# A change to a kernel

A Trainium2 kernel in raw Bass. Each change is traced through the code before it is run; then its result is given, and at the end why.

## The inputs

From the reference program:

~~~python
D_MODEL = 1024
BATCH = 1
SEQ = 256
DEPTH = 2
N_MIXERS = 4
ALPHA = (2 * DEPTH) ** 0.25
BETA = (8 * DEPTH) ** -0.25
LN_EPS = 1e-5
ML_HEADS = 4
ML_DV = D_MODEL // ML_HEADS
ML_DK = ML_DV // 2
ML_CHUNK = 64
ML_IN = 2 * ML_HEADS * ML_DK + 2 * D_MODEL + 4 * ML_HEADS
GLA_HEADS = 4
GLA_DK = D_MODEL // 2 // GLA_HEADS
GLA_DV = D_MODEL // GLA_HEADS
GLA_RANK = 16
GLA_TAU = 16.0
GLA_CHUNK = 32
GLA_IN = 2 * GLA_HEADS * GLA_DK + 2 * D_MODEL + 2 * GLA_RANK
LRU_WIDTH = D_MODEL
LRU_BLOCKS = 4
LRU_BW = LRU_WIDTH // LRU_BLOCKS
CONV_WIDTH = 4
LRU_C = 8.0
LRU_IN = 2 * LRU_WIDTH
MLA_HEADS = 8
MLA_NOPE = 128
MLA_ROPE = 64
MLA_DV = 128
MLA_Q_RANK = 384
MLA_KV_RANK = 256
MLA_IN = MLA_Q_RANK + MLA_KV_RANK + MLA_ROPE
ROPE_THETA = 10000.0
Q_BLOCK = 128
N_EXPERTS = 16
EXPERT_FF = 1024
CAPACITY_FACTOR = 2
N_MLSTM = (DEPTH - 0 + N_MIXERS - 1) // N_MIXERS
N_GLA = (DEPTH - 1 + N_MIXERS - 1) // N_MIXERS
N_LRU = (DEPTH - 2 + N_MIXERS - 1) // N_MIXERS
HEAD_DIM = 64
def setup_inputs(seed=0):
    out = dict(first_inputs(seed))
    for name, value in second_inputs(seed + 1).items():
        if name != "x":
            out[name + "_2"] = value
    for name, value in third_inputs(seed + 2).items():
        if name != "x":
            out[name + "_3"] = value
    return out
def setup_inputs(seed=0):
    import zlib
    import numpy as np
    out = dict(_drawn_inputs(seed))
    spreads = {}
    factors = {'mlstm_norm_g': 3.41,
     'gla_norm_g': 3.893,
     'l0_norm_g_2': 4.005,
     'l0_nsa_gate_b_2': 5.298,
     'l0_cmp_pe_k_2': 8.0,
     'mem_norm_g_2': 8.0,
     'pool_scale_3': 2.822,
     'c_w_in_3': 5.794,
     'c_w_out_3': 5.714,
     'rel_bias_3': 8.0,
     'final_norm_3': 2.789}
    for name, (base, spread) in spreads.items():
        noise = np.random.default_rng([zlib.crc32(name.encode()), seed]).standard_normal(out[name].shape)
        drawn = base * np.exp(spread * noise) if base else spread * noise
        out[name] = jnp.asarray(drawn.astype(out[name].dtype))
    for name, factor in factors.items():
        out[name] = (out[name] * factor).astype(out[name].dtype)
    return out
~~~

## The kernel

This version passes the check below. Parts that the changes do not touch are left out, as marked.

~~~python
import math
from contextlib import ExitStack, contextmanager
import numpy as np
import concourse.bass as bass
from concourse import mybir
F32 = mybir.dt.float32
F32R = mybir.dt.float32r
I32 = mybir.dt.int32
ALU = mybir.AluOpType
ACT = mybir.ActivationFunctionType
AX = mybir.AxisListType.X
P = 128
T = 256
TT = T // P
D = 1024
DC = D // P
BANK = 512
# ... lines 18 to 21 left out
HIGHS = 2 * (SLOTS - RING)
LEAD = HIGHS - 1
# ... lines 24 to 91 left out
class Machine:
# ... lines 93 to 114 left out
        self.xT_r = self.place("xT_halves", [P, DC, 2, T], F32R, self.at["xT"])
# ... lines 116 to 121 left out
        self.ps = ctx.enter_context(nc.psum_tensor("accumulators", [P, 8, BANK], F32))
# ... lines 123 to 126 left out
        self.block = None
# ... lines 128 to 131 left out
        self.late = None
        self.slot_loaded = [ctx.enter_context(nc.semaphore(f"slot{i}_loaded")) for i in range(SLOTS)]
        self.used = ctx.enter_context(nc.semaphore("weights_used"))
# ... lines 135 to 163 left out
    def add_unit(self, stream, u, parts, sizes):
        slots = range(RING) if sizes else range(SLOTS)
        slot = min(slots, key=lambda i: (self.free_at[i], i))
        after = self.free_at[slot]
# ... lines 168 to 170 left out
        for size in sizes:
            q = min(range(HIGHS), key=lambda i: (self.high_free[i], i))
            home = RING + q // 2
            piece = Piece(len(self.pieces), stream, u, at, size, q, max(self.high_free[q], self.free_at[home]))
# ... lines 175 to 190 left out
        after = max(self.free_at[slot:slot + 2])
# ... lines 192 to 213 left out
    def highs(self, act, end):
        while self.highs_made < min(end, len(self.pieces)):
            p = self.pieces[self.highs_made]
            if p.start == 0:
                p.stream.wait_loaded(act, p.unit)
            if p.after > 0:
                act.wait_ge(self.used, p.after)
            act.copy(p.high(), p.raw()).then_inc(self.high_ready, 1)
            self.highs_made += 1
# ... lines 223 to 264 left out
    def stage(self, title, *names, joined=False):
        mine, other = self.sets[self.turn], self.sets[1 - self.turn]
        self.turn = 1 - self.turn
        assert len(names) <= SET
        self.stages += 1
        if not joined:
            self.close()
            self.block = self.region.enter_context(self.nc.Block(f"{title}_s{self.stages}", no_gpsimd_drain=True))
            self.xT_made = None
        else:
            self.entries += 4
        entries, before = self.entries, self.stages - 1
        @self.block.gpsimd
        def _(pool):
            if joined:
                pool.wait_ge(self.entered, entries)
            pool.sem_clear(range(other[0].num, other[-1].num + 1))
            pool.sem_inc(self.cleared, 1)
        if joined:
            @self.block.sync
            def _(sp):
                sp.wait_ge(self.cleared, before)
                sp.sem_inc(self.entered, 1)
            @self.block.tensor
            def _(pe):
                pe.wait_ge(self.cleared, before)
            @self.block.scalar
            def _(act):
                act.wait_ge(self.cleared, before)
                act.sem_inc(self.entered, 1)
            @self.block.vector
            def _(dve):
                dve.wait_ge(self.cleared, before)
                dve.sem_inc(self.entered, 1)
        yield self.block, {n: mine[i] for i, n in enumerate(names)}
# ... lines 300 to 310 left out
        self.n, self.stream, self.unit, self.start, self.size, self.buffer, self.after = n, stream, unit, start, size, buffer, after
# ... lines 312 to 319 left out
class Stream:
# ... lines 321 to 342 left out
    def wait_used(self, eng, u):
        eng.wait_ge(self.m.used, self.end[u])
    def piece(self, i):
        return self.pieces[0][0].n + i
# ... lines 347 to 402 left out
def three(pe, out, left, right, start, stop, **kw):
    for i, (a, b) in enumerate(PASSES):
        last = pe.matmul(out, left[a], right[b], start=(start and i == 0), stop=(stop and i == 2), **kw)
    return last
# ... lines 407 to 413 left out
def bview(ap, axis, n):
    u = ap.unsqueeze(axis)
    shape = list(u.shape)
    shape[axis] = n
    return u.to_broadcast(shape)
class RmsTail:
# ... lines 420 to 451 left out
    def residual(self, dve, s, acc, add, last, t, h):
# ... lines 453 to 457 left out
        dve.scalar_tensor_tensor(self.half(t, h), acc(t, h), by, self.half(t, h), ALU.mult, ALU.add).then_inc(s["residual"], 1)
    def warm_root(self, act, s):
        act.activation(self.warm, self.m.const("ones")[:, 0:1], ACT.Sqrt).then_inc(s["warmed"], 1)
    def scalar(self, act, s):
# ... lines 462 to 469 left out
        def high(t, c):
            act.wait_ge(s["turned"], (DC * t + c) // 2 + 1)
            act.activation(self.m.xT_r[:, c, 0, t * P:(t + 1) * P], self.turn(t, c), ACT.Copy, scale=gain[:, c:c + 1]).then_inc(s["scalar_moved"], 1)
# ... lines 473 to 498 left out
    def vector(self, dve, s, acc, add, last):
# ... lines 500 to 522 left out
        def low(t, c):
            dve.wait_ge(s["scalar_moved"], (DC * t + c) // 2 * 2 + 2)
            dve.scalar_tensor_tensor(self.m.xT_r[:, c, 1, t * P:(t + 1) * P], self.turn(t, c), gain[:, c:c + 1],
                                     self.m.xT_r[:, c, 0, t * P:(t + 1) * P].bitcast(F32), ALU.mult, ALU.subtract).then_inc(s["vector_moved"], 1)
# ... lines 527 to 551 left out
class LateTail(RmsTail):
# ... lines 553 to 555 left out
        self.rows_of = m.work[:, 2048:2304]
    def pair(self, c):
        bank = ((4, 5, 6, 7) if self.bank == 4 else (4, 5, 2, 3))[c // 2]
# ... lines 559 to 574 left out
    def spread(self, pe, spread):
# ... lines 576 to 579 left out
        last.then_inc(spread, 1)
        pe.sem_inc(m.entered, 1)
        m.late = None
    def moved(self, dve, spread, spread_moved):
        dve.wait_ge(spread, 1)
        dve.tensor_copy(self.rows_of, self.m.ps[:, 6, 0:T]).then_inc(spread_moved, 1)
        dve.wait_ge(spread_moved, 1)
    def scalar(self, act, s):
# ... lines 588 to 594 left out
        def high(c):
            act.wait_ge(s["turned"], c // 2 + 1)
            act.activation(self.m.xT_r[:, c, 0, :], self.pair(c), ACT.Copy, scale=gain[:, c:c + 1]).then_inc(s["scalar_moved"], 1)
# ... lines 598 to 620 left out
    def vector(self, dve, s, acc, add, last):
# ... lines 622 to 624 left out
        def low(c):
            dve.wait_ge(s["scalar_moved"], c // 2 * 2 + 2)
            dve.scalar_tensor_tensor(self.m.xT_r[:, c, 1, :], self.pair(c), gain[:, c:c + 1],
                                     self.m.xT_r[:, c, 0, :].bitcast(F32), ALU.mult, ALU.subtract).then_inc(s["vector_moved"], 1)
# ... lines 629 to 639 left out
        self.m.late = self
# ... lines 641 to 665 left out
class LnTail:
# ... lines 667 to 761 left out
    def normed(self, dve, s, residual):
# ... lines 763 to 765 left out
        def piece(t, h):
            residual(t, h).then_inc(s["residual"], 1)
# ... lines 768 to 810 left out
class Out:
    def __init__(self, m, stream, chunks, lhs, tail, bank=0, hidden=None):
        self.m, self.stream, self.chunks, self.lhs, self.tail, self.bank, self.hidden = m, stream, chunks, lhs, tail, bank, hidden
        tail.bank = (bank + 4) % 8
# ... lines 815 to 820 left out
    def product(self, pe, i, t, h, last=False):
# ... lines 822 to 847 left out
    def highs(self, act, i):
        self.m.highs(act, self.stream.piece(i))
# ... lines 850 to 855 left out
    def vector(self, dve, s, add=1.0):
# ... lines 857 to 860 left out
        self.m, self.stream, self.chunks, self.tail = m, stream, chunks, tail
# ... lines 862 to 915 left out
def mlstm(m, in_stream, out_stream, tail):
# ... lines 917 to 940 left out
    spread = m.ps[:, 5, :].rearrange("p (d t) -> p d t", d=2)
# ... lines 942 to 956 left out
    joined = JoinedOut(m, out_stream, DC, lambda c, t: [x[:, t * P:(t + 1) * P] for x in chunk(c)], tail)
    with m.stage("mlstm", *proj.names, *joined.names, "exp_in", "exp_out", "gates_ready", "rows_turned", "m_ready", "em_ready", "back_turned",
# ... lines 959 to 962 left out
        def _(sp):
# ... lines 964 to 966 left out
            joined.sync(sp, s, lambda eng: eng.wait_ge(s["sums_ready"], 2 * H))
        @block.tensor
        def _(pe):
# ... lines 970 to 1002 left out
            def sums(h, d):
# ... lines 1004 to 1008 left out
                else:
                    pe.wait_ge(s["scaled"], 2 * h + 2)
# ... lines 1011 to 1063 left out
        def _(act):
            def exponentials(h):
                act.wait_ge(s["limited"], 2 * h + 2)
                W = Wt[h % 2]
                act.activation(W[:, 0, 0, :], spread[:, 0, P:T], ACT.Exp, scale=-1.0, bias=cols[:, 0, h, 0, 0:1]).then_inc(s["exp_done"], 1)
                act.activation(W[:, 1, 2, :], spread[:, 1, 0:P], ACT.Exp, scale=-1.0, bias=cols[:, 0, h, 1, 1:2]).then_inc(s["exp_done"], 1)
# ... lines 1070 to 1073 left out
            def scale(h):
                act.wait_ge(s["factors"], 2 * h + 1)
                for t in range(TT):
                    act.activation(h_acc[h][:, t, :], out(t), ACT.Copy, scale=dc[h][:, 0, t:t + 1]).then_inc(s["scaled"], 1)
# ... lines 1078 to 1084 left out
            def between(u, k):
# ... lines 1086 to 1097 left out
                if at == (3, 0):
                    act.wait_ge(s["columns_turned"], 1)
                    for i in range(tiles):
                        _, turned_to, places = m.column_tile(i)
                        act.copy(places, turned_to).then_inc(s["columns_moved"], 1)
# ... lines 1103 to 1125 left out
        def _(dve):
# ... lines 1127 to 1152 left out
            def combine(h):
                acc = h_acc[h]
                dve.wait_ge(s["scaled"], 2 * h + 2)
# ... lines 1156 to 1163 left out
            def normal(h):
                dve.wait_ge(s["std_ready"], h + 1)
                link(dve.reciprocal(rstd[h], rstd[h]))
                for t in range(TT):
                    acc = h_acc[h][:, t, :]
                    link(dve.tensor_scalar(acc, acc, mv[h][:, 2 * t:2 * t + 1], rstd[h][:, t:t + 1], ALU.subtract, ALU.mult))
            def gate(h):
# ... lines 1171 to 1242 left out
def moe(m, stream, layer, tail, after_rows, under=None):
# ... lines 1244 to 1267 left out
    gate, up, down, turn = (bank_pair(k) for k in (0, 2, 4, 6))
# ... lines 1269 to 1275 left out
    with m.stage("moe", "max_ready", "exp_ready", "steps", "aff_ready", "aff_turned", "pos_ready", "pos_turned", "sel_ready", "selg_ready",
# ... lines 1277 to 1298 left out
        def _(pe):
# ... lines 1300 to 1360 left out
            for q in range(QUADS):
                for j in range(0, 3 * DC, 2):
# ... lines 1363 to 1393 left out
                    acc = (gate, up, down)[j // DC]
                    for c in range(4):
                        at = j % DC // 4 * 4 + c
                        for half in range(2):
                            for e in duo:
                                tokens = xin[:, at, q * P + e * CAP:q * P + (e + 1) * CAP] if j < 2 * DC else hT[:, at, e * CAP:(e + 1) * CAP]
                                last = pe.matmul(acc[e * CAP:(e + 1) * CAP, half * BANK:(half + 1) * BANK], tokens,
# ... lines 1401 to 1409 left out
        def _(act):
# ... lines 1411 to 1421 left out
            for t in range(TT):
                act.copy(m.x_permuted[:, t], m.x[:, t, :].rearrange("p (d c) -> p c d", c=DC)).then_inc(s["permuted"], 1)
            xin_first()
            xin_rest(0)
            for q in range(QUADS):
                stream.wait_used(act, STEP * (3 * q + 1) - 1)
                act.activation(sg, gate, ACT.Silu).then_inc(s["gate_done"], 1)
                if q == 0:
                    xin_rest(1)
                    act.wait_ge(s["scatter_turned"], 1)
                    act.copy(scatter[:, 2:4].rearrange("p q t -> p (q t)"), m.ps[:, 7, :]).then_inc(s["scatter_moved"], 1)
# ... lines 1433 to 1439 left out
                act.copy(out[:, 0:BANK], down[:, 0:BANK]).then_inc(s["scalar_half"], 1)
            tail.scalar(act, s)
            m.highs(act, stream_after(m, stream).piece(2))
        @block.vector
        def _(dve):
# ... lines 1445 to 1454 left out
            def chosen(t, e0, e1):
                link(dve.tensor_tensor(sel[:, t, e0:e1], bview(slot_no, 1, e1 - e0), bview(pos[:, t, e0:e1], 2, CAP), ALU.is_equal))
# ... lines 1457 to 1463 left out
            dve.tensor_tensor(aff, logits, bview(rmax, 2, E), ALU.subtract).then_inc(s["max_ready"], 1)
# ... lines 1465 to 1467 left out
            dve.tensor_tensor(aff, aff, bview(rsum, 2, E), ALU.mult).then_inc(s["aff_ready"], 1)
# ... lines 1469 to 1485 left out
            for t in range(TT):
                dve.tensor_tensor(selg[:, t], sel[:, t], bview(aff[:, t, :], 2, CAP), ALU.mult).then_inc(s["selg_ready"], 1)
# ... lines 1488 to 1514 left out
            m.lows(dve, stream_after(m, stream).piece(2))
# ... lines 1516 to 1521 left out
def gla(m, in_stream, out_stream, tail):
# ... lines 1523 to 1562 left out
    joined = JoinedOut(m, out_stream, DC, lambda c, t: [x[:, t * P:(t + 1) * P] for x in chunk(c)], tail)
    with m.stage("gla", *proj.names, *joined.names, "gate_w_scaled", "bias_ready", "gates_made", "sizes", "exp_out", "ln_out", "steps", "sums_ready",
# ... lines 1565 to 1567 left out
        def _(sp):
            in_stream.fill(sp, in_stream.n)
            joined.sync(sp, s, lambda eng: eng.wait_ge(s["out_ready"], H))
        @block.tensor
        def _(pe):
# ... lines 1573 to 1641 left out
            joined.tensor(pe, s, before, lambda: moved(3))
        @block.scalar
        def _(act):
# ... lines 1645 to 1669 left out
            def keep(h):
                act.wait_ge(s["out_ready"], h + 1)
                act.copy(h_acc[h], out).then_inc(s["kept"], 1)
# ... lines 1673 to 1712 left out
            for u in range(n):
                for k in range(4):
                    proj.highs(act, u, k)
# ... lines 1716 to 1719 left out
            joined.scalar(act, s)
        @block.vector
        def _(dve):
# ... lines 1723 to 1743 left out
            def weigh(h):
# ... lines 1745 to 1747 left out
                for d in range(2):
                    keep = m.const("keep_fwd" if d == 0 else "keep_bwd")
                    dve.scalar_tensor_tensor(Wf[h % 2][:, d, 0:2, :], scores(d)[:, 0:2, :], DK ** -0.5, bview(keep, 1, 2), ALU.mult, ALU.mult).then_inc(s["weights_ready"], 1)
# ... lines 1751 to 1759 left out
            def normal(h):
                dve.wait_ge(s["std_ready"], h + 1)
                link(dve.reciprocal(rstd[h], rstd[h]))
                for t in range(TT):
                    acc = h_acc[h][:, t, :]
                    link(dve.tensor_scalar(acc, acc, mv[h][:, 2 * t:2 * t + 1], rstd[h][:, t:t + 1], ALU.subtract, ALU.mult))
            def gate(h):
# ... lines 1767 to 1774 left out
            def between(u, k):
# ... lines 1776 to 1789 left out
                if at == (6, 0):
                    gate(0)
                    gate(1)
# ... lines 1793 to 1811 left out
            gate(2)
            gate(3)
            rest(2)
            rest(3)
            joined.vector(dve, s)
# ... lines 1817 to 1821 left out
def rms_turned(m, src, gain, rows, eps=1e-6):
    gcol = m.columns[gain]
    scaled = m.work[:, 0:2 * D].rearrange("p (t n) -> p t n", t=TT)
# ... lines 1825 to 1830 left out
    with m.stage("rms_turned", "row_steps", "rows_ready", "squares", "mean_ready", "std_ready", "scaled", "steps", "turned", "vector_moved",
                 "scalar_moved") as (block, s):
        @block.scalar
        def _(act):
# ... lines 1835 to 1840 left out
            act.activation(scaled[:, 1, :], src[:, 1, :], ACT.Copy, scale=ss[:, 1:2]).then_inc(s["scaled"], 1)
            for c in range(DC):
                act.wait_ge(s["turned"], c // 2 * 2 + 2)
                act.activation(m.xT_r[:, c, 0, :], half(c), ACT.Copy, scale=gcol[:, c:c + 1]).then_inc(s["scalar_moved"], 1)
        @block.vector
        def _(dve):
# ... lines 1847 to 1854 left out
            dve.tensor_scalar(scaled[:, 0, :], src[:, 0, :], ss[:, 0:1], None, ALU.mult).then_inc(s["steps"], 1)
            for c in range(DC):
                dve.wait_ge(s["scalar_moved"], c // 2 * 2 + 2)
                dve.scalar_tensor_tensor(m.xT_r[:, c, 1, :], half(c), gcol[:, c:c + 1], m.xT_r[:, c, 0, :].bitcast(F32), ALU.mult,
                                         ALU.subtract).then_inc(s["vector_moved"], 1)
        @block.tensor
        def _(pe):
            pe.wait_ge(s["steps"], 2)
            pe.wait_ge(s["scaled"], 1)
            for c in range(DC):
                for t in range(TT):
                    last = pe.transpose(half(c)[:, t * P:(t + 1) * P], scaled[:, t, c * P:(c + 1) * P], ident)
# ... lines 1867 to 1872 left out
class MemoryUnder:
    names = ("memory_loaded", "positions_loaded", "piece_loaded", "squares", "mean_ready", "root_ready", "scaled", "memory_turned", "memory_moved",
# ... lines 1875 to 1877 left out
    def __init__(self, m, a, rows, tiles):
# ... lines 1879 to 1885 left out
        self.late, self.early = w[:, 1024:2048], w[:, 5120:6144]
# ... lines 1887 to 1922 left out
    def tensor(self, pe, s, q, j):
# ... lines 1924 to 1928 left out
        if q == 0 and j in (18, 20):
            if j == 18:
                pe.wait_ge(s["scaled"], TT)
# ... lines 1932 to 1942 left out
        if q in (1, 2) and j in self.STEPS:
# ... lines 1944 to 1949 left out
            for c in range(2):
                x, first, last_one = memT[:, 2 * i + c, :], i == 0 and c == 0, i == 3 and c == 1
                for b in range(2):
                    pe.matmul(m.ps[:, 0, b * T:(b + 1) * T], w[:, c, b * P:(b + 1) * P], x, start=(first and b == 0), stop=last_one, skip_group_check=True)
                for t in range(TT):
                    last = pe.matmul(m.ps[:, 1, t * T:(t + 1) * T], x[:, t * P:(t + 1) * P], w[:, c, T:2 * T], start=(first and t == 0), stop=last_one,
                                     skip_group_check=True)
            last.then_inc(s["piece_used"], 1)
    def scalar(self, act, s, q):
# ... lines 1959 to 1970 left out
        if q in (1, 2):
            act.wait_ge(s["piece_used"], 4 * q)
            act.copy(self.early if q == 1 else self.late, m.ps[:, 0:2, :].rearrange("p b n -> p (b n)")).then_inc(s["kept"], 1)
        if q == 3:
# ... lines 1975 to 1978 left out
            act.copy(self.kept, self.late).then_inc(s["passed_on"], 1)
    def normed(self, dve, s):
# ... lines 1981 to 1985 left out
        for t in range(TT):
            dve.tensor_scalar(self.mem[:, t, :], self.mem[:, t, :], self.ss[:, t:t + 1], None, ALU.mult).then_inc(s["scaled"], 1)
# ... lines 1988 to 1996 left out
    def angles(self, dve, s):
# ... lines 1998 to 2006 left out
        for part in (TURN, TURN_LOW, TURN_LAST):
            link(dve.scalar_tensor_tensor(sin, k, -part, sin, ALU.mult, ALU.add))
# ... lines 2009 to 2014 left out
class Projection:
    SCALAR = ("plain", "silu", "turned", "half_silu", "row_silu", "row_sigmoid", "index", "head_rows", "low_rank")
    VECTOR = ("plain", "swapped", "paired", "index", "gates", "head_rows", "scaled")
# ... lines 2018 to 2031 left out
    def highs(self, act, u, k):
        self.m.highs(act, self.stream.at(u, 2 * k).n + 1 + LEAD)
    def lows(self, dve, u, k):
        self.m.lows(dve, self.stream.at(u, 2 * k).n + 1 + LEAD)
    def quarter(self, pe, s, u, k):
# ... lines 2037 to 2041 left out
        for c in (2 * k, 2 * k + 1):
# ... lines 2043 to 2047 left out
            x = [m.xT_r[:, c, k, :] for k in range(2)]
            def turned(i):
                return three(pe, self.block(u, i), [y[:, i * P:(i + 1) * P] for y in w], x, first and i % 2 == 0, last_one, skip_group_check=True)
            def plain(t, out, a, n, alone=True):
                return three(pe, out, [y[:, t * P:(t + 1) * P] for y in x], [y[:, a:a + n] for y in w], first and (alone or t == 0), last_one,
                             skip_group_check=True)
# ... lines 2054 to 2056 left out
            elif kind in ("gates", "low_rank"):
                last = three(pe, self.banks(u)[0:self.width(u), 0, 0:T], w, x, first, last_one)
# ... lines 2059 to 2073 left out
    def leave_scalar(self, act, s, u):
        kind, z = self.kinds[u], self.places[u]
        if kind in ("paired", "gates", "scaled"):
# ... lines 2077 to 2080 left out
        if kind == "swapped":
            act.copy(z.rearrange("p i t -> p (i t)"), flat).then_inc(s["raw"], 1)
        elif kind == "head_rows":
            act.copy(z[:, 0], banks[:, 0, :].rearrange("p (h n) -> p h n", h=2)).then_inc(s["scalar_freed"], 1)
        elif kind == "low_rank":
            act.copy(z, banks[0:self.width(u), 0, 0:T]).then_inc(s["scalar_freed"], 1)
        elif kind == "turned":
            act.copy(z.rearrange("p i t -> p (i t)"), flat).then_inc(s["scalar_freed"], 1)
        elif kind == "index":
            act.copy(z[0], banks[:, 0, 0:T]).then_inc(s["scalar_freed"], 1)
        elif kind == "plain":
            act.copy(z[:, 0, :], banks[:, 0, 0:self.width(u)]).then_inc(s["scalar_freed"], 1)
# ... lines 2093 to 2096 left out
        else:
            act.copy(z[:, 0:2, :].rearrange("p i t -> p (i t)"), banks[:, 0, :]).then_inc(s["scalar_freed"], 1)
            act.activation(z[:, 2:4, :].rearrange("p i t -> p (i t)"), banks[:, 1, :], ACT.Silu).then_inc(s["scalar_freed"], 1)
    def leave_vector(self, dve, s, u, link):
# ... lines 2101 to 2104 left out
        elif kind == "scaled":
            self.stream.wait_done(dve, u)
            dve.tensor_tensor(z, banks.rearrange("p b (i t) -> p (b i) t", i=2), bview(self.cos, 1, 4), ALU.mult).then_inc(s["vector_freed"], 1)
# ... lines 2108 to 2116 left out
        elif kind == "swapped":
            for h in range(2):
# ... lines 2119 to 2121 left out
                link(dve.tensor_tensor(t, turned, bview(self.sin[rows], 1, 2), ALU.mult))
                if h == 1:
                    dve.sem_inc(s["vector_freed"], 1)
                link(dve.tensor_tensor(zz, zz, bview(self.cos[rows], 1, 2), ALU.mult))
                link(dve.tensor_tensor(zz, zz, t, ALU.add))
            dve.sem_inc(s["rotated"], 1)
        elif kind == "paired":
# ... lines 2129 to 2132 left out
            c, sn = bview(self.cos, 1, 2), bview(self.sin, 1, 2)
# ... lines 2134 to 2141 left out
class Pair:
    def __init__(self, q, k, v, rows, gate, high, low, causal=True, out=((6, 384), (7, 384)), own=None, compressed=None):
        self.q, self.k, self.v, self.rows, self.gate, self.high, self.low = q, k, v, rows, gate, high, low
# ... lines 2145 to 2153 left out
class Heads:
# ... lines 2155 to 2180 left out
    def limit(self, dve, s, i, link):
# ... lines 2182 to 2187 left out
        if u.causal:
            link(dve.scalar_tensor_tensor(L, m.ps[:, 4:6, 0:n], -self.scale, bview(m.const("neg_rows"), 1, 2), ALU.mult, ALU.subtract))
# ... lines 2190 to 2218 left out
    def weigh(self, dve, s, i, link):
# ... lines 2220 to 2232 left out
        if u.compressed:
            dve.tensor_tensor(self.cs[p], self.cs[p], bview(sums[:, 0:2], 2, NCMP), ALU.mult).then_inc(s["weights"], 1)
# ... lines 2235 to 2255 left out
    def move_scalar(self, act, s, i):
        n = self.units[i].length()
        act.wait_ge(s["weights_turned"], i + 1)
        act.copy(self.PT[:, 1, 0:n], self.m.ps[:, 7, 0:n]).then_inc(s["scalar_turned"], 1)
    def answer(self, pe, s, i):
# ... lines 2261 to 2263 left out
        joined = u.rows[0] == u.rows[1]
        for t in range(TT):
            bank, col = u.out[t]
            for k in u.parts(t):
                a = u.at(t, k)
                for b in range(2):
                    last = pe.matmul(m.ps[u.rows[b], bank, col:col + P], u.v(b, k), self.PT[:, b, a * P:(a + 1) * P],
                                     start=(k == 0 and not (joined and b == 1)), stop=(k == u.parts(t)[-1] and not joined), skip_group_check=True)
            if joined:
                rows = slice(32 * t, 32 * t + NCMP)
                last = pe.matmul(m.ps[u.rows[0], bank, col:col + P], u.compressed[1][rows, :], self.ct[rows, :], start=False, stop=True,
                                 skip_group_check=True)
        last.then_inc(s["summed"], 1)
    def sums_out(self, u):
        rows = self.out_rows(u)
        (bank, col), (other, _) = u.out
        if other != bank:
            return self.m.ps[rows, bank:bank + 2, col:col + P]
        return self.m.ps[rows, bank, col:col + T].rearrange("p (t n) -> p t n", t=TT)
    def out_rows(self, u):
        return u.rows[0] if u.rows[0] == u.rows[1] else slice(None)
    def gate(self, dve, s, i):
        u = self.units[i]
        dve.wait_ge(s["summed"], i + 1)
        g = u.gate[self.out_rows(u)].rearrange("p (t n) -> p t n", t=TT)
        dve.tensor_tensor(g, self.sums_out(u), g, ALU.mult).then_inc(s["gated"], 1)
    def high(self, act, s, i):
# ... lines 2291 to 2293 left out
        act.copy(u.high[rows], u.gate[rows]).then_inc(s["high"], 1)
    def low(self, dve, s, i):
# ... lines 2296 to 2298 left out
        dve.tensor_tensor(u.low[rows], u.gate[rows], u.high[rows].bitcast(F32), ALU.subtract).then_inc(s["low"], 1)
# ... lines 2300 to 2313 left out
def even_layer(m, in_stream, out_stream, a, kvm, cos, sin, tiles_stored):
# ... lines 2315 to 2327 left out
    constant, hidden, keys = m.small[:, 74:75], m.small[:, 76:106], m.small[:, 108:123]
# ... lines 2329 to 2355 left out
    tail = RmsTail(m, w[:, 0:256], "l1_norm_g")
# ... lines 2357 to 2360 left out
    with m.stage("even", *proj.names, *heads.names, *tail.names, "pe_turned", "pe_moved", "hidden", "constant_ready", "hidden_ready", "made", "keys_ready",
# ... lines 2362 to 2370 left out
        def _(pe):
            def compress(k):
                for l in range(16 * k, 16 * k + 16):
                    for b in range(2):
                        rows = slice(b * HD, (b + 1) * HD)
                        pe.matmul(m.ps[rows, 7, 0:2 * NCMP].rearrange("p (g n) -> p g n", g=2), w1[rows, l, :],
                                  tokens[rows, :, l:l + 16 * NCMP - 15:16], start=(l == 0), stop=(l == 31), skip_group_check=True)
                        last = pe.matmul(m.ps[rows, 7, 32:33], w1[rows, l, :], pe_columns[rows, l:l + 1], start=False,
                                         stop=(l == 31), skip_group_check=True)
                if k == 1:
                    last.then_inc(s["hidden"], 1)
            def keys_made():
                pe.wait_ge(s["hidden_ready"], 1)
                for g in range(2):
                    pe.matmul(m.ps[g * HD:(g + 1) * HD, 6, 0:NCMP], w2[0:HD, :], hidden[0:HD, g * NCMP:(g + 1) * NCMP], start=True, stop=True)
                    for t in range(TT):
                        last = pe.matmul(m.ps[32 * t:32 * t + NCMP, 6, P + g * HD:P + (g + 1) * HD], hidden[HD:P, g * NCMP:(g + 1) * NCMP],
# ... lines 2388 to 2443 left out
        def _(act):
            def between(u, k):
                if k == 0 and u > 0:
                    proj.leave_scalar(act, s, u - 1)
                if u == 1 and k == 3:
                    act.wait_ge(s["pe_turned"], 1)
                    act.copy(pe_columns, m.ps[:, 6, 0:32]).then_inc(s["pe_moved"], 1)
                if u == 3 and k == 0:
                    act.wait_ge(s["constant_ready"], 1)
                    act.activation(hidden, m.ps[:, 7, 0:2 * NCMP], ACT.Silu, bias=constant).then_inc(s["hidden_ready"], 1)
# ... lines 2454 to 2464 left out
            for u in range(n):
                for k in range(4):
                    proj.highs(act, u, k)
                    between(u, k)
            proj.leave_scalar(act, s, n - 1)
            for i in range(early, apart):
                out.highs(act, 6 + 2 * (i - early))
# ... lines 2472 to 2480 left out
        def _(dve):
            rotary = chain(dve, s["rotary_steps"])
            link = chain(dve, s["head_steps"])
            def between(u, k):
                if u > 0 and k == (1 if proj.kinds[u - 1] == "swapped" else 0):
                    proj.leave_vector(dve, s, u - 1, rotary)
                if u == 3 and k == 0:
                    dve.wait_ge(s["hidden"], 1)
# ... lines 2489 to 2492 left out
                    dve.tensor_tensor(gates, gates, bview(gate_bias, 1, TT), ALU.add).then_inc(s["biased"], 1)
# ... lines 2494 to 2506 left out
                if u >= first:
# ... lines 2508 to 2511 left out
                    else:
# ... lines 2513 to 2517 left out
                        heads.gate(dve, s, i)
# ... lines 2519 to 2524 left out
            for i in range(early, apart):
# ... lines 2526 to 2533 left out
                heads.gate(dve, s, i)
# ... lines 2535 to 2538 left out
            heads.gate(dve, s, apart)
# ... lines 2540 to 2545 left out
def odd_layer(m, in_stream, out_stream, a, kvm, cos, sin):
    H = RET_HEADS
    ar, w = m.arena, m.work
    RQ, RK, RV, RZ, EQ_EZ = (0, 7), (1, 8), (2, 3, 9, 10), (4, 5, 11, 12), 6
# ... lines 2550 to 2564 left out
    v, gate = ([rows(u) for u in us] for us in (RV, RZ))
    high = [blocks(u, m.arena_r) for u in RZ]
    low = [blocks(u, m.arena_r) for u in RQ[:1] + RK[:1] + RQ[1:] + RK[1:]]
# ... lines 2568 to 2571 left out
    tail = LateTail(m, w[:, 0:256], "ffn1_norm_0", a["final_norm_g_2"], w[:, 5120:6144])
    product = Out(m, out_stream, len(chunks), lambda c, t: [x[:, t * P:(t + 1) * P] for x in chunks[c]], tail)
    with m.stage("odd", *proj.names, *heads.names, *("out_" + n for n in tail.names), "decay_loaded", "ret_scores", "decayed", "out_ready", "var_ready", "std_ready", "shift_ready",
                 "normed", "gated_rows", "turned", "high_moved", "low_moved", joined=True) as (block, s):
# ... lines 2576 to 2655 left out
        def _(act):
# ... lines 2657 to 2663 left out
            def moved(h, r):
                act.wait_ge(s["turned"], 2 * h + r + 1)
                act.copy(high[h][:, 2 * r:2 * r + 2, :].rearrange("p c t -> p (c t)"), m.ps[:, 7, :]).then_inc(s["high_moved"], 1)
# ... lines 2667 to 2679 left out
            for u in range(n):
                for k in range(4):
                    proj.highs(act, u, k)
                    between(u, k)
            proj.leave_scalar(act, s, n - 1)
            product.highs(act, 6)
# ... lines 2686 to 2689 left out
        def _(dve):
# ... lines 2691 to 2709 left out
            def gated_rows(h):
                dve.wait_ge(s["normed"], 2 * h + 2)
                dve.wait_ge(s["scalar_freed"], proj.scalar_count[RZ[h]])
                dve.tensor_tensor(v[h], v[h], gate[h], ALU.mult).then_inc(s["gated_rows"], 1)
# ... lines 2714 to 2717 left out
            def between(u, k):
                if k == 0 and u > 0:
                    proj.leave_vector(dve, s, u - 1, rotary)
                if (u, k) in ((3, 1), (4, 1), (9, 2), (10, 2)):
                    decayed({3: 0, 4: 1, 9: 2, 10: 3}[u])
                if (u, k) in ((3, 3), (4, 3), (10, 1), (11, 1)):
                    factors({3: 0, 4: 1, 10: 2, 11: 3}[u])
                if (u, k) in ((5, 1), (6, 1), (12, 1)):
                    gated_rows({5: 0, 6: 1, 12: 2}[u])
                if u in (5, 6, 12) and k >= 2:
                    low_moved({5: 0, 6: 1, 12: 2}[u], k - 2)
                if (u, k) in ((7, 1), (8, 1)):
                    heads.limit(dve, s, u - 7, link)
                if (u, k) in ((7, 2), (8, 2)):
                    heads.weigh(dve, s, u - 7, link)
                if (u, k) in ((7, 3), (8, 3)):
                    heads.move_vector(dve, s, u - 7, link)
                if (u, k) in ((8, 0), (9, 0)):
                    heads.gate(dve, s, u - 8)
                    heads.low(dve, s, u - 8)
            for u in range(n):
                for k in range(4):
                    proj.lows(dve, u, k)
                    between(u, k)
            gated_rows(3)
            product.lows(dve, 6)
            for r in range(2):
                low_moved(3, r)
            product.vector(dve, own)
def second_block(m, q, a, under):
    kvm = [x.rearrange("p (i t) -> p i t", i=4) for x in (under.kept, under.early)]
    rms_turned(m, m.x, "l0_norm_g", m.norm_rows[1])
    even_layer(m, next(q), next(q), a, kvm[0], *under.attn, under.store_tiles)
    odd_layer(m, next(q), next(q), a, kvm[1], *under.ret)
def ffn(m, gu_stream, down_stream, tail):
    hT = m.arena_r[:, 0:2 * FFC * T].rearrange("p (k c t) -> p k c t", k=2, c=FFC)
    gate, prod = (m.work[:, a:a + 2 * BANK].rearrange("p (j n) -> p j n", j=2) for a in (0, 2 * BANK))
    gs, ds = gu_stream, down_stream
    n = D_FF // T
    out = Out(m, ds, FFC, lambda c, t: [hT[:, k, c, t * P:(t + 1) * P] for k in range(2)], tail, 4)
# ... lines 2758 to 2764 stand in the diff
            tail.sync(sp, s)
            ds.fill(sp, ds.n)
            tail.store(sp, s)
        @block.tensor
# ... lines 2769 to 2781 stand in the diff
                            p.wait(pe)
                        if u == 0 and part == 0:
# ... lines 2784 to 2791 stand in the diff
                        late.spread(pe, s["spread"])
# ... lines 2793 to 2798 stand in the diff
            tail.tensor(pe, s)
        @block.scalar
        def _(act):
            def rounded(u):
                act.wait_ge(s["hidden"], u + 1)
# ... lines 2804 to 2813 stand in the diff
        @block.vector
        def _(dve):
            def rest(u):
                dve.wait_ge(s["hidden_high"], u + 1)
                dve.tensor_tensor(half(1, u), prod[:, u % 2, :], half(0, u).bitcast(F32), ALU.subtract).then_inc(s["hidden_low"], 1)
            for u in range(n):
# ... lines 2820 to 2834 stand in the diff
            out.vector(dve, s, late.halved)
def pool_conv(m, in_stream, out_stream, a, tail):
    C = 4
    ar, w = m.arena, m.work
    uT = ar[:, 3072:6144].rearrange("p (c t) -> p c t", c=12)
    late = m.late
    proj = Projection(m, in_stream, ("scaled", "scaled", "scaled"), [uT[:, C * u:C * u + C, :] for u in range(3)], late.rows_of)
    with m.stage("pool_conv_in", *proj.names, "spread", "spread_moved", joined=True) as (block, s):
        @block.sync
        def _(sp):
            in_stream.fill(sp, in_stream.n)
        @block.tensor
        def _(pe):
            for u in range(3):
                for k in range(4):
                    proj.quarter(pe, s, u, k)
                if u == 0:
                    late.spread(pe, s["spread"])
        @block.scalar
        def _(act):
            for u in range(3):
                for k in range(4):
                    proj.highs(act, u, k)
        @block.vector
        def _(dve):
            for u in range(3):
                for k in range(4):
                    proj.lows(dve, u, k)
                    if u > 0 and k == 0:
                        if u == 1:
                            late.moved(dve, s["spread"], s["spread_moved"])
                        proj.leave_vector(dve, s, u - 1, None)
            proj.leave_vector(dve, s, 2, None)
    yT = ar[:, 6144:8192].rearrange("p (c t) -> p c t", c=DC)
    high = m.arena_r[:, 3072:5120].rearrange("p (c t) -> p c t", c=DC)
    low = m.arena_r[:, 6144:8192].rearrange("p (c t) -> p c t", c=DC)
    dm = ar[:, 8192:9216].rearrange("p (c t) -> p c t", c=C)
    pw = ar[:, 9216:9728].rearrange("p (c d) -> p c d", c=C)
    PAD = CONV_K - 1
    zp = ar[:, 9728:9728 + C * (T + PAD)].rearrange("p (c t) -> p c t", c=C)
    acc = ar[:, 10880:11904].rearrange("p (c t) -> p c t", c=C)
# ... lines 2876 to 2887 left out
    with m.stage("pool_conv", "weights_loaded", "cw_turned", "means_ready", "pooled", "sig_out", "conv_done", "acc_turned", "eps_added",
# ... lines 2889 to 2899 left out
        def _(dve):
# ... lines 2901 to 2918 left out
            for k in range(CONV_K):
                for c in range(VC):
                    if k == 0:
                        dve.tensor_scalar(acc[:, c, :], zp[:, c, 0:T], cw[:, c, 0:1], cb[:, c:c + 1], ALU.mult,
                                          ALU.add).then_inc(s["taps"], 1)
                    else:
                        dve.wait_ge(s["taps"], (k - 1) * VC + c + 1)
                        dve.scalar_tensor_tensor(acc[:, c, :], zp[:, c, k:k + T], cw[:, c, k:k + 1], acc[:, c, :],
                                                 ALU.mult, ALU.add).then_inc(s["taps"], 1)
            for c in range(VC, C):
                dve.wait_ge(s["diagonal_used"], (c - VC + 1) * CONV_K)
                dve.tensor_scalar(acc[:, c, :], m.ps[:, c, 0:T], cb[:, c:c + 1], None, ALU.add).then_inc(s["taps"], 1)
# ... lines 2931 to 2942 left out
        def _(pe):
# ... lines 2944 to 2957 left out
            for t in range(TT):
                for c in range(C):
                    last = pe.transpose(m.ps[:, 4 + t, c * P:(c + 1) * P], acc[:, c, t * P:(t + 1) * P], ident)
# ... lines 2961 to 2968 left out
        def _(act):
# ... lines 2970 to 2981 left out
            for c in range(0, DC, 2):
# ... lines 2983 to 2986 left out
                act.copy(high[:, c:c + 2, :], yT[:, c:c + 2, :]).then_inc(s["high_ready"], 1)
# ... lines 2988 to 2990 left out
class SelectedHeads(Heads):
# ... lines 2992 to 3002 left out
    def limit(self, dve, s, i, link):
# ... lines 3004 to 3011 left out
        link(dve.tensor_tensor(L, L, bview(self.neg, 1, 2), ALU.subtract))
# ... lines 3013 to 3016 left out
    def high(self, act, s, i):
        u = self.units[i]
        act.wait_ge(s["summed"], i + 1)
        act.copy(u.high.rearrange("p (t n) -> p t n", t=TT), self.sums_out(u)).then_inc(s["high"], 1)
    def low(self, dve, s, i):
        u = self.units[i]
        high, low = (x.rearrange("p (t n) -> p t n", t=TT) for x in (u.high, u.low))
# ... lines 3024 to 3026 left out
def selected_attention(m, in_stream, out_stream, tiles, tail):
# ... lines 3028 to 3056 left out
    with m.stage("selected", *proj.names, *heads.names, *("out_" + n for n in tail.names), "index_scores", "relu_out", "index_steps", "index_used", "chosen", joined=True) as (block, s):
# ... lines 3058 to 3127 left out
        def _(act):
# ... lines 3129 to 3152 left out
            for u in range(n):
                for k in range(4):
                    proj.highs(act, u, k)
                    between(u, k)
            proj.leave_scalar(act, s, n - 1)
            for i in range(early, len(units)):
                out.highs(act, min(6 + 2 * (i - early), len(units)))
# ... lines 3160 to 3229 left out
def third_block(m, q, a, rows, tiles, out):
    scratch = m.work[:, 4096:4352]
    for layer in range(DEPTH):
        ffn(m, next(q), next(q), (LateTail if layer == 0 else RmsTail)(m, scratch, f"mix_norm_{layer}"))
        tail = LateTail(m, scratch, f"ffn2_norm_{layer}")
# ... lines 3235 to 3238 left out
        if layer + 1 < DEPTH:
            ffn(m, next(q), next(q), LateTail(m, scratch, f"ffn1_norm_{layer + 1}"))
        else:
            ffn(m, next(q), next(q), RmsTail(m, scratch, None, a["final_norm_3"], m.work[:, 4864:5888], out))
# ... lines 3243 to 3281 left out
def begin(m, x, gate_b):
# ... lines 3283 to 3285 left out
    def place(k, t, c):
        return m.xT_r[:, c:c + 2, k, t * P:(t + 1) * P]
    with m.stage("begin", "first_rows", "last_rows", "ident_loaded", "turned", "high_moved", "low_moved", "router_zeroed") as (block, s):
# ... lines 3289 to 3313 left out
        def _(act):
            for t in range(TT):
                for c in range(0, DC, 2):
                    act.wait_ge(s["turned"], (DC * t + c) // 2 + 1)
                    act.copy(place(0, t, c), pair(t, c)).then_inc(s["high_moved"], 1)
            m.highs(act, 1)
# ... lines 3320 to 3332 left out
        tail = LnTail(m, layer, 0, norms[0] + (a["moe_router"][layer],), banks, "router")
# ... lines 3334 to 3337 left out
        after = LnTail(m, layer, 1, norms[1], ((0, 1, 4, 5), (2, 3, 6, 7)), "mixer" if layer == 0 else None,
                       m.work[:, 0:2048].rearrange("p (t c n) -> p t c n", t=TT, c=DC))
# ... lines 3340 to 3371 left out
~~~

## The check

Each version is built for the chip and then run in the instruction-level simulator with its race detector on. The run must end, and the outputs must be finite and agree with the reference within bounds. A version can fail by a data race, a semaphore race, a deadlock, NaN or inf, wrong values, a read of memory that it has not written, or a refusal by the build. The simulator fills memory that was never written with NaN and refuses most reads of bytes that still belong to an earlier tile. The race detector takes semaphore waits and drains, with what follows from them, as order. Queue order serves between TensorE's matmuls and transposes, except in the row-tile case below; on another engine it does not order a compute instruction's write after an earlier compute instruction's read, whatever the distance. It also counts as data races, when nothing orders them, two engines on one PSUM bank and 32-partition quadrant, reads included; two matmuls from different row tiles of one tiling mode into one bank and quadrant; and two Pool instructions in which different Q7 cores both read or both write the same 16 partitions, the cores being counted from each operand's start partition. A wait on an engine's compute instruction covers its earlier compute instructions. Most reads of SBUF or PSUM bytes last written under another tensor's name are refused, padding included.

## Change 1, to the kernel above

~~~diff
--- before.py
+++ after.py
@@ -2758,7 +2758,14 @@
     late = m.late
     def half(k, u):
         return hT[:, k, 2 * u:2 * u + 2, :].rearrange("p c t -> p (c t)")
-    with m.stage("ffn", "silu_out", "hidden", "hidden_high", "hidden_low", "scaled", "spread", "spread_moved", *tail.names, joined=True) as (block, s):
+    def bank(u, part, f):
+        return u % 2 * 4 + part * 2 + f
+    def sides(u, part):
+        acc = m.ps[:, bank(u, part, 0):bank(u, part, 0) + 2, :]
+        return acc[:, :, 0:T], acc[:, :, T:2 * T]
+    def two(x, u):
+        return x[:, u % 2, :].rearrange("p (f t) -> p f t", f=2)
+    with m.stage("ffn", "silu_out", "gate_copied", "gate_summed", "up_copied", "up_summed", "hidden", "hidden_high", "hidden_low", "scaled", "spread", "spread_moved", *tail.names, joined=True) as (block, s):
         @block.sync
         def _(sp):
             gs.fill(sp, gs.n)
@@ -2769,13 +2776,14 @@
         def _(pe):
             for u in range(n):
                 for part in range(2):
-                    acc = m.ps[:, u % 2 * 2 + part, :]
                     pieces = gs.pieces[2 * u + part]
                     if u >= 2:
                         if part == 0:
-                            pe.wait_ge(s["scaled"], u - 1)
+                            pe.wait_ge(s["gate_summed"], u - 1)
                         else:
-                            pe.wait_ge(s["hidden"], u - 1)
+                            pe.wait_ge(s["up_summed"], u - 1)
+                    if (u, part) == (1, 1):
+                        pe.wait_ge(s["spread_moved"], 1)
                     for c in range(DC):
                         p = pieces[c // 4]
                         if c % 4 == 0:
@@ -2784,8 +2792,10 @@
                             m.wait_xT(pe, c)
                         w = [x.rearrange("p (c n) -> p c n", c=4)[:, c % 4] for x in (p.high(), p.low())]
                         for f in range(2):
-                            last = three(pe, acc[:, f * T:(f + 1) * T], [x[:, f * P:(f + 1) * P] for x in w], [m.xT_r[:, c, k, :] for k in range(2)],
-                                         f == 0 and c == 0, c == DC - 1, skip_group_check=True)
+                            high, low = (x[:, f * P:(f + 1) * P] for x in w)
+                            acc = m.ps[:, bank(u, part, f), :]
+                            pe.matmul(acc, high, m.xT_r[:, c, :, :].rearrange("p k t -> p (k t)"), start=(c == 0), stop=False, skip_group_check=True)
+                            last = pe.matmul(acc[:, 0:T], low, m.xT_r[:, c, 0, :], start=False, stop=(c == DC - 1), skip_group_check=True)
                         if c % 4 == 3:
                             last.then_inc(m.used, 1)
                     if u == 0 and part == 0:
@@ -2793,6 +2803,7 @@
             def hidden(pe, u):
                 pe.wait_ge(s["hidden_low"], u + 1)
             out.hidden = hidden
+            pe.wait_ge(s["up_summed"], n - 1)
             for i in range(FFC - 2):
                 out.chunk(pe, i)
             out.finish(pe, s["answered"])
@@ -2804,10 +2815,19 @@
                 act.copy(half(0, u), prod[:, u % 2, :]).then_inc(s["hidden_high"], 1)
             for u in range(n):
                 m.highs(act, gs.piece(4 * u + 2 + LEAD))
+                gs.wait_used(act, 2 * u)
+                if u >= 2:
+                    act.wait_ge(s["hidden"], u - 1)
+                act.copy(two(gate, u), sides(u, 0)[0]).then_inc(s["gate_copied"], 1)
                 act.wait_ge(s["scaled"], u + 1)
                 act.activation(gate[:, u % 2, :], gate[:, u % 2, :], ACT.Silu).then_inc(s["silu_out"], 1)
                 if u > 0:
                     rounded(u - 1)
+                m.highs(act, gs.piece(4 * u + 4 + LEAD) - 1)
+                gs.wait_used(act, 2 * u + 1)
+                if u >= 2:
+                    act.wait_ge(s["hidden_low"], u - 1)
+                act.copy(two(prod, u), sides(u, 1)[0]).then_inc(s["up_copied"], 1)
             m.highs(act, gs.piece(4 * n - 1 + LEAD))
             rounded(n - 1)
             out.scalar(act, s)
@@ -2820,15 +2840,16 @@
                 m.lows(dve, gs.piece(4 * u + 2 + LEAD))
                 if u == 0:
                     late.moved(dve, s["spread"], s["spread_moved"])
-                gs.wait_used(dve, 2 * u)
-                dve.tensor_tensor(gate[:, u % 2, :].rearrange("p (j t) -> p j t", j=2), m.ps[:, u % 2 * 2, :].rearrange("p (j t) -> p j t", j=2),
-                                  bview(late.rows_of, 1, 2), ALU.mult).then_inc(s["scaled"], 1)
+                dve.wait_ge(s["gate_copied"], u + 1)
+                dve.tensor_tensor(two(gate, u), sides(u, 0)[1], two(gate, u), ALU.add).then_inc(s["gate_summed"], 1)
+                dve.wait_ge(s["gate_summed"], u + 1)
+                dve.tensor_tensor(two(gate, u), two(gate, u), bview(late.rows_of, 1, 2), ALU.mult).then_inc(s["scaled"], 1)
                 m.lows(dve, gs.piece(4 * u + 4 + LEAD) - 1)
-                gs.wait_used(dve, 2 * u + 1)
+                dve.wait_ge(s["up_copied"], u + 1)
+                dve.tensor_tensor(two(prod, u), sides(u, 1)[1], two(prod, u), ALU.add).then_inc(s["up_summed"], 1)
                 dve.wait_ge(s["silu_out"], u + 1)
-                if u >= 2:
-                    dve.wait_ge(s["hidden_low"], u - 1)
-                dve.tensor_tensor(prod[:, u % 2, :], gate[:, u % 2, :], m.ps[:, u % 2 * 2 + 1, :], ALU.mult).then_inc(s["hidden"], 1)
+                dve.wait_ge(s["up_summed"], u + 1)
+                dve.tensor_tensor(prod[:, u % 2, :], gate[:, u % 2, :], prod[:, u % 2, :], ALU.mult).then_inc(s["hidden"], 1)
                 if u > 0:
                     rest(u - 1)
             rest(n - 1)
~~~

### Trace

1. The hunks, in order.
   - Helpers: `bank(u, part, f) = u%2*4 + part*2 + f`, so all eight PSUM banks serve. `sides` gives columns 0:256 and 256:512 of two banks, and `two` views 512 columns as [P,2,256]. Four semaphores are added to the stage.
   - PE waits: `gate_summed` and `up_summed` replace `scaled` and `hidden`; `spread_moved` is awaited at (1,1).
   - PE products: one 512-column matmul and one 256-column matmul replace three.
   - Before the output product, PE waits for `up_summed` n-1.
   - ACT copies the left sides into `gate` and `prod`, with new waits.
   - DVE adds the right sides, then scales and multiplies in SBUF.

2. Arithmetic. The first matmul puts high·x_high in columns 0:256 and high·x_low in 256:512. The second adds low·x_high in 0:256. Left plus right is the three-pass sum. One moving row is 2·256 = 512 fp32, and the output is one 2 KiB bank, within the limits. `start=(c == 0)` clears that whole bank once; at c=0 the second matmul finds its bits set and adds. The right half never receives `stop`. By the Trainium skill's PSUM page `last_mm` behaves like 0x0, and `skip_group_check=True` is given. No wrong sum follows.

3. Operands. `act.copy(two(gate, u), sides(u, 0)[0])` is [P,2,256] on both sides. The DVE add has one PSUM input and one SBUF input, which is within the rule of at most one PSUM tensor. For f=0,1 the bank order matches the `(f t)` layout of `half`. Legal.

4. PSUM reuse. Unit 0 uses banks 0-3, unit 1 banks 4-7, unit 2 banks 0-3 again. For u=2, part 0, PE waits `gate_summed` ≥ 1, the DVE read of unit 0, which itself follows `gate_copied` ≥ 1. Part 1 waits `up_summed` ≥ 1 likewise. ACT and DVE never meet in a bank, because each add waits for its copy.

5. Can unit 1 strike the preceding late tail? `pair(c)` lies in banks 4-7 or 4,5,2,3. PE has passed `m.wait_xT(pe, c)` for c=0..7 during unit 0, part 0, so the moves out of those banks precede banks 2,3 and 4,5. `moved` reads bank 6; PE waits `spread_moved` before writing banks 6,7 at (1,1). Closed for what is printed.

6. Output product. `Out(..., 4)` uses banks from 4. The wait `up_summed` ≥ n-1 covers unit n-2. If n is odd, unit n-1 lies in banks 0-3 and this suffices. If n is even, unit n-1 lies in 4-7 and the wait is one short. `D_FF` is not printed, so this stays open and is not held against the change.

7. Progress of ACT and DVE.
   - u=0: ACT copies gate (`gate_copied` 1), DVE adds and scales (`scaled` 1), ACT does Silu, then copies up after use count 1. DVE sums up and multiplies (`hidden` 1).
   - u=1: ACT's `rounded(0)` needs `hidden` 1, already made.
   - u=2: the gate copy needs `hidden` ≥ 1. The up copy needs `hidden_low` ≥ 1, made by `rest(0)` in DVE trip 1 from ACT's trip 1.
   - Last: after trip n-1, `rounded(n-1)` and `rest(n-1)` finish.
   
   `m.highs` to `4u+2+LEAD` covers piece 4u+3 when LEAD ≥ 1. The later call reaches index 4u+2+LEAD, whose buffer, by the HIGHS = LEAD+1 rotation, was last held by piece 4u+1, consumed by gate u. No cycle appears.

8. SBUF reuse of `gate` and `prod` inside the stage. The unit 2 gate copy overwrites slot 0, last read by unit 0's multiplication; `hidden` ≥ 1 covers it. The unit 2 up copy overwrites `prod` slot 0, read by ACT `rounded(0)` and DVE `rest(0)`; `hidden_low` ≥ 1 covers both. These close.

9. Who else held `gate`'s bytes before unit 0? `gate` is `m.work[:, 0:1024]`, and slot 0 is 0:512. Third-block tails use `scratch = m.work[:, 4096:4352]`, disjoint. The odd layer ends with `LateTail(m, w[:, 0:256], "ffn1_norm_0", ...)`, whose scratch is inside slot 0. That late tail sets `self.m.late = self`, and the next consumer is the third block's first `ffn`, a joined stage.

10. What orders the first write to slot 0?
   - Before: DVE ran `late.moved(dve, s["spread"], s["spread_moved"])`, which waits `spread` ≥ 1, and only then wrote `gate`. PE had finished the spread, and earlier DVE work came first through `spread`.
   - After: ACT runs `gs.wait_used(act, 0)` and at once `act.copy(two(gate, 0), ...)`. The last `m.used` increment for this unit is `if c % 4 == 3: last.then_inc(m.used, 1)` at c=7. PE issues `late.spread(pe, s["spread"])` after that. At u=0 there is no `hidden` wait, and ACT never waits for `spread` or `spread_moved`.
   
   The copy can therefore run before or during the spread.

11. Does the spread read the scratch? Its body is left out. It must fill `m.ps[:, 6, 0:T]`, 256 columns on all partitions, with a per-row factor, which `rows_of` then receives; a [P,256] scratch has the width of two 128×128 diagonal operands. That reading is an inference. If it holds, PE's read of `work[:, 0:256]`, and perhaps DVE's filling of it, are unordered with ACT's copy. `wait_xT` does not help: it covers the xT moves, while the row factor is deliberately late.

12. Other cross-stage bytes: `prod` is 1024:2048 and `rows_of` 2048:2304, not overlapped by either printed scratch. The semaphore count against `SET` cannot be formed; stages such as "odd" list far more names.

13. Weighing. Arithmetic, banks within the loop and progress hold. The strongest fault is the first gate copy moving from DVE after `moved` to ACT before the spread, over the odd layer's tail scratch at `work[:, 0:256]`. The forecast is a data race there, with the unseen body of `spread` the main doubt and the parity of n a smaller one that would also be a race in PSUM.

Verdict before the run: it fails with a data race (chance of passing: 35 in 100).

### Result

The version failed with a data race.

~~~text
RaceCondition: Single-core race (core 0)
WRITE(work_54) without proper synchronization with prior op READ(work_54) which is PE instruction #5650, but this WRITE is only synchronized with PE instructions through #5648.
Prior Instruction I-11117 :  PE Matmult out=[dt.float32@accumulators_set+3200:[[4096, 128], [1, 128]]] in=[dt.float32@work_54_set+128:[[6144, 128], [1, 128]], dt.float32@constants_60_set+128:[[2195, 128], [1, 128]]] start_tensor_calc=True stop_tensor_calc=True tile_size=(128, 128) tile_position=(0, 0)  update:S[set0_9]++1
Current Instruction I-12181 : ACT TensorCopy wait:S[weights_used]>=384 out=[dt.float32@work_54_set:[[6144, 128], [1, 512]]] in=[dt.float32@accumulators_set:[[4096, 128], [512, 2], [1, 256]]]  update:S[set0_1]++1
~~~

## Trying a fix

Steps 10 and 11 found it: PE instruction #5650 is the spread's read of `work[:, 128:256]` into bank 6, signalling `spread` (set0_9). ACT's first gate copy covers PE only through #5648. A repair must make that copy await `spread`.

~~~diff
--- before.py
+++ after.py
@@ -2817,4 +2817,6 @@
                 m.highs(act, gs.piece(4 * u + 2 + LEAD))
                 gs.wait_used(act, 2 * u)
+                if u == 0:
+                    act.wait_ge(s["spread"], 1)
                 if u >= 2:
                     act.wait_ge(s["hidden"], u - 1)
~~~

The increment of `spread` sits on the matmul that the message names, so the wait puts that read and earlier PE work before ACT's write. PE reaches the spread without any unit 0 copy, so no cycle appears. What remains is a fault hidden behind this one: the even case of n, where `up_summed` n-1 would be one short, or an earlier reader of `gate` or `prod` in a left-out line. The deliberate n-1 makes odd n likely. Chance of passing: 80 in 100.

The patched version passed the check.

The message shows that the first gate copy had to follow the spread; the pass shows that the wait is enough and that PE reaches the spread without that copy. The patched version was not run on a chip. The patch cures the fault and gives up only the overlap of the unit 0 gate copy with the spread. "The deliberate n-1 makes odd n likely" is a guess, since `D_FF` is not printed. No other printed place needs the same wait.

## Why change 1 failed

A reader on PE and a later writer on ACT need a wait that covers the read itself; a use count raised before the spread is issued does not. The rule comes from the message, and the Trainium skill's architecture overview agrees: engines run in parallel and need a semaphore between conflicting accesses to the same memory. Before the change DVE wrote `gate` after `late.moved`, whose wait on `spread` protected these bytes. A chip could get wrong row factors, depending on timing (not run).

The trace in hindsight. The forecast before the run was right, and step 10 decided it. False: step 7, "covers piece 4u+3 when LEAD ≥ 1". The end is exclusive, so the call stops at 4u+1+LEAD, and 4u+3 needs LEAD ≥ 2; the later call makes it otherwise, so no cycle follows.

Step 11 rested on left-out lines of `spread`; the message confirms its main guess, that the spread reads the scratch. Step 6's doubt over even n is settled for the simulator by the pass, since the patched version leaves that wait alone and shows no such fault there.

To carry over. When the first write of a reused buffer moves to another engine, list the waits the old writer ran before it, including those inside helper calls, and check that the new writer is still ordered after every earlier read and write of the buffer that those waits covered.
